# A change to a kernel

A Trainium2 kernel in raw Bass. Each change is traced through the code before it is run; then its result is given, and at the end why.

## The inputs

From the reference program:

~~~python
D_MODEL = 1024
BATCH = 1
SEQ = 256
DEPTH = 2
CHUNK = 64
Q_BLOCK = 128
PLE_DIM = 256
MLA_HEADS = 16
MLA_Q_LORA = D_MODEL // 2
MLA_KV_LORA = D_MODEL // 4
MLA_NOPE = 128
MLA_ROPE = 64
MLA_V = 128
ROPE_THETA = 10000.0
GLA_HEADS = 4
GLA_QK = D_MODEL // 2
GLA_VD = D_MODEL
GLA_DK = GLA_QK // GLA_HEADS
GLA_DV = GLA_VD // GLA_HEADS
GLA_GATE_RANK = 16
GLA_TAU = 16.0
D_FF = 2816
CONV_W = 3
N_MLA = (DEPTH + 1) // 2
N_GLA = DEPTH // 2
DN_ALPHA = (2 * DEPTH) ** 0.25
DN_BETA = (8 * DEPTH) ** -0.25
EPS = 1e-5
NEG_INF = -1e30
N_META = 16
N_A = DEPTH // 2
N_B = DEPTH - N_A
N_HEADS = 8
HEAD_DIM = D_MODEL // N_HEADS
CONV_WIDTH = 3
BLOCK = 128
PAD = (-N_META) % BLOCK
LN_EPS = 1e-5
DEEPNORM_ALPHA = (2 * DEPTH) ** 0.25
DEEPNORM_BETA = (8 * DEPTH) ** -0.25
NEG_INF_2 = -1e30
_drawn_inputs = setup_inputs
def setup_inputs(seed=0):
    out = dict(first_inputs(seed))
    for name, value in second_inputs(seed + 1).items():
        if name != "x":
            out[name + "_2"] = value
    return out
def setup_inputs(seed=0):
    import zlib
    import numpy as np
    out = dict(_drawn_inputs(seed))
    spreads = {}
    factors = {'mla_q_norm': 8.0,
     'mla_kv_norm': 8.0,
     'mla_w_uk': 2.784,
     'gla_b_a': 5.992,
     'gla_o_norm': 33.534,
     'ln1_g': 3.667,
     'ln1_b': 3.928,
     'ln2_g': 3.893,
     'ln2_b': 3.982,
     'ffn_conv_b': 8.0,
     'ple_b_gate': 54.844,
     'f_bias_2': 60.552}
    for name, (base, spread) in spreads.items():
        noise = np.random.default_rng([zlib.crc32(name.encode()), seed]).standard_normal(out[name].shape)
        drawn = base * np.exp(spread * noise) if base else spread * noise
        out[name] = __import__('jax').numpy.asarray(drawn.astype(out[name].dtype))
    for name, factor in factors.items():
        out[name] = (out[name] * factor).astype(out[name].dtype)
    return out
~~~

## The kernel

This version passes the check below. Parts that the changes do not touch are left out, as marked.

~~~python
from contextlib import ExitStack
import numpy as np
import concourse.bass as bass
from concourse import mybir
F32 = mybir.dt.float32
F32R = mybir.dt.float32r
I32 = mybir.dt.int32
ALU = mybir.AluOpType
ACT = mybir.ActivationFunctionType
AX_X = mybir.AxisListType.X
P = 128
D = 1024
KD = D // P
SEQ = 256
META = 16
# ... lines 16 to 18 left out
NF = FF // P
UNIT = 8 * P
RING = 4
CHUNK = 64
ALPHA = 4 ** 0.25
EPS = 1e-5
NEG = -1e30
MLA_SCALE = 192 ** -0.5
# ... lines 27 to 31 left out
PHASES = [("mla_in", 7)]
# ... lines 33 to 40 left out
BASE = {}
UNITS = 0
for _name, _n in PHASES:
    BASE[_name] = UNITS
    UNITS += _n
LN = {"mla": 0, "ffn0": 1, "gla": 2, "ffn1": 3, "ffn2": 4, "conv": 5, "ffn3": 6, "ffn4": 7, "att": 8, "ffn5": 9}
X_SPLIT = {}
for _i, _s in enumerate(["init", "ln0", "ln1", "ple0", "ln2", "ln3", "ple1", "ln4", "ln5", "ln6", "ln7", "ln8"]):
    X_SPLIT[_s] = 8 * _i
H_SPLIT = {}
# ... lines 51 to 53 left out
    H_SPLIT[_s] = _c
# ... lines 55 to 58 left out
COL = {}
# ... lines 60 to 70 left out
    return slice(0, T) if f in (2, 3) else TOK
def build(nc, stream, xT, metaT, pT, pos, params, consts, causal, wa2, out):
    ctx = ExitStack()
    with ctx:
# ... lines 75 to 87 left out
        h_hi = sb("h_hi", [P, NF, T], F32R)
        h_lo = sb("h_lo", [P, NF, T], F32R)
# ... lines 90 to 97 left out
        ones = sb("ones", [P, P])
        cols = sb("cols", [P, 60])
# ... lines 100 to 102 left out
        ps = ctx.enter_context(nc.psum_tensor("ps", [P, 8, 512], F32))
# ... lines 104 to 132 left out
        g_osq = view(work, 4096, 8, SEQ)
        g_mu = view(work, 3072, 4, SEQ)
        g_var = view(work, 6144, 4, SEQ)
# ... lines 136 to 146 left out
        g_o = view(yf, 0, 8, SEQ)
# ... lines 148 to 157 left out
        mask_m = view(tmp, 1024, 384)
        posf = view(tmp, 1408, SEQ)
        posi = view(tmp, 1664, SEQ).bitcast(I32)
        sm_m = view(tmp, 1408, 2, 384)
# ... lines 162 to 171 left out
        mask_a = view(tmp, 544, 416)
        sm_a = view(tmp, 960, 2, 416)
        pt_a = view(tmp, 1792, 2, 384)
        ptm_a = view(tmp, 2560, 2, SEQ)
        cq_col = view(cols, 44, 2, 8)
# ... lines 177 to 184 left out
        x_split = sem("x_split")
        meta_split = sem("meta_split")
        h_hi_ready = sem("h_hi_ready")
        h_split = sem("h_split")
        act_step = sem("act_step")
        dve_step = sem("dve_step")
# ... lines 191 to 220 left out
        scores = sem("scores")
        maxed = sem("maxed")
        exped = sem("exped")
        probs = sem("probs")
        turned = sem("turned")
        turned_sb = sem("turned_sb")
        mixed = sem("mixed")
# ... lines 228 to 250 left out
        upd_ready = sem("upd_ready")
        state_ready = sem("state_ready")
        go_ready = sem("go_ready")
        go_copied = sem("go_copied")
        go_sq = sem("go_sq")
        go_sums = sem("go_sums")
        go_mean = sem("go_mean")
        go_var = sem("go_var")
        go_std = sem("go_std")
# ... lines 260 to 262 left out
        go_sub = sem("go_sub")
        go_mul = sem("go_mul")
# ... lines 265 to 278 left out
        def each_unit(eng, phase, body, n=None, first=0):
            n = n or dict(PHASES)[phase]
            base = BASE[phase] + first
            turns = n // RING - (base + n + RING > UNITS)
            if turns < 2:
                turns = 0
            else:
                with eng.Fori(0, turns) as it:
                    for r in range(RING):
                        body(base + RING * it + r, (base + r) % RING, RING * it + r, 2 * it + r // 2, r)
            for i in range(RING * turns, n):
                body(base + i, (base + i) % RING, i, i // 2, i % RING)
# ... lines 291 to 311 left out
        def _(act):
# ... lines 313 to 319 left out
            steps = [0]
            def link(ins):
                steps[0] += 1
                ins.then_inc(act_step, 1)
                act.wait_ge(act_step, steps[0])
            def squares(k, tiles, cols):
                for n in tiles:
                    act.wait_ge(y_ready, KD * k + n + 1)
                    nc.scalar.activation(sq[:, n, cols], y[:, n, cols], ACT.Square).then_inc(sq_ready, 1)
            cell = [0]
            def spare(func):
                at = cell[0]
                cell[0] += 1
                nc.scalar.activation(idle[0:1, at:at + 1], ones1[0:1, 0:1], func)
            def warm(func):
                spare(func)
            def hold():
                spare(ACT.Copy)
            def layer_norm(k, cols):
                n_cols = cols.stop - cols.start
                warm(ACT.Sqrt)
                act.wait_ge(stats_ready, k + 1)
                nc.scalar.activation(var[:, cols], ps[:, 6, 0:n_cols], ACT.Square, scale=1.0 / D).then_inc(meansq_ready, 1)
                nc.scalar.activation(mu[:, cols], ps[:, 6, 0:n_cols], ACT.Copy, scale=1.0 / D).then_inc(mean_ready, 1)
                act.wait_ge(var_ready, k + 1)
                nc.scalar.activation(var[:, cols], var[:, cols], ACT.Sqrt).then_inc(std_ready, 1)
                for n in range(KD):
                    act.wait_ge(normed, KD * k + n + 1)
                    nc.scalar.activation(x[:, n, cols], y[:, n, cols], ACT.Identity, scale=pcol("ln_g", KD * k + n),
                                         bias=pcol("ln_b", KD * k + n)).then_inc(x_ready, 1)
# ... lines 350 to 365 stand in the diff
                        if a - first >= 2:
                            act.wait_ge(mixed, a - 1)
                        nc.scalar.activation(pt[:, a % 2, :], ps[:, 6 + a % 2, 0:384], ACT.Copy).then_inc(turned_sb, 1)
                        if ptm is not None:
                            nc.scalar.activation(ptm[0:META, a % 2, :], ps[0:META, 2 + a % 2, 0:SEQ],
                                                 ACT.Copy).then_inc(turned_sb, 1)
                    if t >= 2:
                        a = first + t - 2
                        act.wait_ge(mixed, a + 1)
                        nc.scalar.activation(h_hi[:, h_base + t - 2, TOK], ps[:, a % 2, 0:SEQ], ACT.Copy).then_inc(h_hi_ready, 1)
            def ffn(f):
# ... lines 377 to 379 left out
                def up(u, slot, i, j, r):
                    jb = r // 2
                    if conv:
# ... lines 383 to 385 left out
                        nc.scalar.activation(tap[:, jb, 0:n_cols], ps[:, slot, 0:n_cols], ACT.Identity,
                                             scale=par[:, bass.ds(COL["conv_w"] + (3 * f + 2) * 2 * NF + i, 1)],
                                             bias=par[:, bass.ds(COL["conv_b"] + f * 2 * NF + i, 1)]).then_inc(done, 1)
# ... lines 389 to 413 left out
            def projected(l, i):
                u = BASE[f"proj{l}"] + i
                act.wait_ge(unit_done, u + 1)
                for b in range(2):
                    two = pp[:, 4 * i + 2 * b:4 * i + 2 * b + 2, :].rearrange("p a b -> p (a b)")
                    nc.scalar.activation(two, ps[:, 4 + b, :], ACT.Copy).then_inc(pp_copied, 1)
                hi(u + RING, u % RING)
            def embedding(l):
                u = BASE[f"gate{l}"]
                for n in range(KD):
                    slot = (u + n) % RING
                    act.wait_ge(unit_done, u + n + 1)
                    nc.scalar.activation(f_act[:, n % 2, 0:SEQ], ps[:, slot, 0:SEQ], ACT.Sigmoid,
                                         bias=pcol("ple_b", KD * l + n)).then_inc(sig_ready, 1)
# ... lines 428 to 463 left out
            for n in range(7):
                act.wait_ge(unit_done, u + n + 1)
                if n < 6:
                    nc.scalar.activation(c_raw[:, n, :], ps[:, (u + n) % RING, 0:SEQ], ACT.Copy).then_inc(c_copied, 1)
                    nc.scalar.activation(c_sq[:, n, :], ps[:, (u + n) % RING, 0:SEQ], ACT.Square).then_inc(c_copied, 1)
                else:
                    nc.scalar.activation(kr_raw, ps[:, (u + n) % RING, 0:SEQ], ACT.Copy).then_inc(c_copied, 1)
                hi(u + n + RING, (u + n) % RING)
            act.wait_ge(c_var, 2)
            nc.scalar.activation(c_rstd, c_rstd, ACT.Sqrt).then_inc(c_std, 1)
            for n in range(6):
# ... lines 475 to 481 stand in the diff
                        act.wait_ge(unit_done, u + 1)
                        if what == "qn":
                            nc.scalar.activation(qn[:, 2 * i:2 * i + 2, :].rearrange("p a b -> p (a b)"), ps[:, slot, :],
                                                 ACT.Copy).then_inc(q_copied, 1)
                        elif what == "qr":
                            nc.scalar.activation(qr_raw[:, 2 * i:2 * i + 2, :].rearrange("p a b -> p (a b)"),
                                                 ps[:, slot, :], ACT.Copy).then_inc(qr_copied, 1)
                        elif what == "kn":
                            for b, bank in enumerate((slot, 6 + i)):
                                nc.scalar.activation(
                                    kn[:, 4 * i + 2 * b:4 * i + 2 * b + 2, :].rearrange("p a b -> p (a b)"),
                                    ps[:, bank, :], ACT.Copy).then_inc(k_copied, 1)
                        else:
                            for m, bank in enumerate((slot, 6 + i)):
# ... lines 496 to 510 left out
            nc.scalar.activation(g_aT[0:32, :], ps[0:32, u % RING, 0:SEQ], ACT.Identity,
                                 bias=ccol("one16")[0:32, :]).then_inc(aT_ready, 1)
# ... lines 513 to 525 left out
            nc.scalar.activation(g_t, g_t, ACT.Ln, bias=1.0).then_inc(ln_ready, 1)
# ... lines 527 to 532 left out
            for m in range(2):
                nc.scalar.activation(g_ed[:, m, :], ps[:, 6 + m, :], ACT.Exp, scale=1.0 / GLA_TAU).then_inc(ed_ready, 1)
            act.wait_ge(tot_ready, 1)
            nc.scalar.activation(g_dec.rearrange("p a b -> p (a b)"), ps[:, 4, 0:16], ACT.Exp,
# ... lines 537 to 544 left out
                act.wait_ge(unit_done, u + 1)
                nc.scalar.activation(g_q[:, i, :], ps[:, u % RING, 0:SEQ], ACT.Copy, scale=GLA_SCALE).then_inc(gq_copied, 1)
                hi(u + RING, u % RING)
            for n in range(8):
                u = BASE["gla_r"] + n
# ... lines 550 to 571 stand in the diff
            plain("gla_o", LN["gla"], TOK)
            layer_norm(LN["gla"], TOK)
            load_p(1)
            ffn(1)
            projected(1, 0)
# ... lines 577 to 580 left out
            layer_norm(LN["ffn2"], slice(0, T))
            for i in range(24):
# ... lines 583 to 587 left out
                if i % 3 == 2:
                    act.wait_ge(hc_ready, n + 1)
                    nc.scalar.activation(h_hi[:, n, :], f_h[:, n % 2, :], ACT.Copy).then_inc(h_hi_ready, 1)
# ... lines 591 to 607 left out
            act.wait_ge(unit_done, u + 1)
            nc.scalar.activation(f_z[0:8, :], ps[0:8, u % RING, 0:T], ACT.Identity, bias=pcol("f_bias")[0:8, :]).then_inc(f_logit, 1)
            link(nc.scalar.activation(f_t[0:8, :], ps[0:8, u % RING, 0:T], ACT.Abs, bias=pcol("f_bias")[0:8, :]))
            link(nc.scalar.activation(f_t[0:8, :], f_t[0:8, :], ACT.Exp, scale=-1.0))
            nc.scalar.activation(f_t[0:8, :], f_t[0:8, :], ACT.Ln, bias=1.0).then_inc(f_ln, 1)
# ... lines 613 to 624 stand in the diff
            ffn(5)
            layer_norm(LN["ffn5"], TOK)
        @block.gpsimd
        def _(pool):
            steps = [0]
            def sums(k, tiles, cw):
                for n in range(1, tiles):
                    pool.wait_ge(y_ready, KD * k + n + 1)
                    pool.wait_ge(sq_ready, KD * k + n + 1)
                    last = n == tiles - 1
                    for acc, src in ((acc1, y), (acc2, sq)):
                        first = src[:, 0, cw] if n == 1 else acc[:, cw]
                        ins = nc.gpsimd.tensor_tensor(acc[:, cw], first, src[:, n, cw], ALU.add)
                        ins.then_inc(sums_ready if last else pool_step, 1)
                    if not last:
# ... lines 640 to 645 stand in the diff
            def lo(u, slot):
                if isinstance(u, int) and u >= UNITS:
                    return
                dve.wait_ge(w_hi_ready, u + 1)
                nc.vector.tensor_tensor(w_lo[:, slot, :], raw[:, slot, :], w_hi[:, slot, :].bitcast(F32),
                                        ALU.subtract).then_inc(w_lo_ready, 1)
            def lo_next(u):
                lo(u + RING, u % RING)
            steps = [0]
            def link(*ins):
                steps[0] += 1
                ins[-1].then_inc(dve_step, 1)
                dve.wait_ge(dve_step, steps[0])
            def residual(k, n, bank, cw):
                nc.vector.scalar_tensor_tensor(y[:, n, cw], x[:, n, cw], ALPHA, ps[:, bank, 0:cw.stop - cw.start],
                                               ALU.mult, ALU.add).then_inc(y_ready, 1)
            def layer_norm(k, cw, split):
# ... lines 663 to 666 left out
                nc.vector.tensor_scalar(var[:, cw], var[:, cw], 0.0, EPS, ALU.max, ALU.add).then_inc(var_ready, 1)
                def less_mean(n):
                    steps[0] += 1
                    nc.vector.tensor_tensor(y[:, n, cw], y[:, n, cw], mu[:, cw], ALU.subtract).then_inc(dve_step, 1)
# ... lines 671 to 674 left out
                link(nc.vector.reciprocal(var[:, cw], var[:, cw]))
                for n in range(KD + 1):
                    if n + 2 < KD:
                        less_mean(n + 2)
                    if n < KD:
                        dve.wait_ge(dve_step, steps[0] - min(2, KD - 1 - n))
                        nc.vector.tensor_tensor(y[:, n, cw], y[:, n, cw], var[:, cw], ALU.mult).then_inc(normed, 1)
                    if n >= 1 and k < 9:
                        m = n - 1
# ... lines 684 to 709 stand in the diff
                        dve.wait_ge(exped, 2 * a + 2)
                        link(nc.vector.reciprocal(cols[:, 8 + at:10 + at], cols[:, at + 2:at + 4]))
                        nc.vector.tensor_scalar(sm[:, a % 2, 0:w0], sm[:, a % 2, 0:w0], cols[:, 8 + at:9 + at], None, ALU.mult)
                        nc.vector.tensor_scalar(sm[:, a % 2, w0:w0 + w1], sm[:, a % 2, w0:w0 + w1],
                                                cols[:, 9 + at:10 + at], None, ALU.mult).then_inc(probs, 1)
                    if t >= 3:
                        n = h_tile + t - 3
                        dve.wait_ge(h_hi_ready, h_base + t - 2)
                        nc.vector.tensor_tensor(h_lo[:, n, TOK], ps[:, (first + t - 3) % 2, 0:SEQ], h_hi[:, n, TOK].bitcast(F32),
                                                ALU.subtract).then_inc(h_split, 1)
            def ffn(f):
# ... lines 721 to 724 left out
                def taps(t, jb, slot, i, dve_count):
                    w = COL["conv_w"] + 3 * f * 2 * NF
                    nc.vector.scalar_tensor_tensor(t[:, jb, 1:SEQ], ps[:, slot, 0:SEQ - 1],
                                                   par[:, bass.ds(w + 2 * NF + i, 1)], t[:, jb, 1:SEQ],
                                                   ALU.mult, ALU.add).then_inc(tapped, 1)
# ... lines 730 to 732 left out
                def up(u, slot, i, j, r):
# ... lines 734 to 742 left out
                    if conv:
# ... lines 744 to 747 left out
                        nc.vector.tensor_tensor(f_h[:, jb, 0:n_cols], f_tu[:, jb, 0:n_cols], f_act[:, jb, 0:n_cols],
                                                ALU.mult).then_inc(h_ready, 1)
                    else:
                        dve.wait_ge(unit_done, u + 1)
                        nc.vector.scalar_tensor_tensor(f_h[:, jb, 0:n_cols], ps[:, slot, 0:n_cols], 0.5,
                                                       f_act[:, jb, 0:n_cols], ALU.mult, ALU.mult).then_inc(h_ready, 1)
                    lo(u + RING, slot)
                    dve.wait_ge(h_hi_ready, base + j + 1)
                    nc.vector.tensor_tensor(h_lo[:, bass.ds(j, 1), cw], f_h[:, jb:jb + 1, 0:n_cols],
                                            h_hi[:, bass.ds(j, 1), cw].bitcast(F32), ALU.subtract).then_inc(h_split, 1)
# ... lines 758 to 772 left out
            def embedding(l):
# ... lines 774 to 776 left out
                for n in range(KD):
                    dve.wait_ge(sig_ready, KD * l + n + 1)
                    link(nc.vector.tensor_tensor(f_act[:, n % 2, 0:SEQ], f_act[:, n % 2, 0:SEQ], pp[:, n, :], ALU.mult))
                    nc.vector.tensor_tensor(x[:, n, TOK], x[:, n, TOK], f_act[:, n % 2, 0:SEQ], ALU.add).then_inc(px_ready, 1)
                    if n < KD - 1:
                        lo_next(u + n)
                    for m in ([n - 1] if 0 < n < KD - 1 else [n - 1, n] if n else []):
                        dve.wait_ge(x_hi_ready, X_SPLIT[f"ple{l}"] + m + 1)
                        nc.vector.tensor_tensor(b_lo[:, m, TOK], x[:, m, TOK], b_hi[:, m, TOK].bitcast(F32),
                                                ALU.subtract).then_inc(x_split, 1)
# ... lines 787 to 792 left out
            def split_p(l):
                for n in range(2):
                    dve.wait_ge(p_hi, 2 * l + n + 1)
                    nc.vector.tensor_tensor(b_lo[:, n, TOK], p_raw[:, n, :], b_hi[:, n, TOK].bitcast(F32),
                                            ALU.subtract).then_inc(p_split, 1)
            def plain(phase, k, cw, per=1):
                n_units = dict(PHASES)[phase]
# ... lines 800 to 806 left out
            nc.vector.memset(ones[:, :], 1.0).then_inc(zeroed, 1)
# ... lines 808 to 810 left out
            for n in range(KD):
                dve.wait_ge(x_hi_ready, n + 1)
                nc.vector.tensor_tensor(a_lo[:, n, TOK], x[:, n, TOK], a_hi[:, n, TOK].bitcast(F32),
                                        ALU.subtract).then_inc(x_split, 1)
# ... lines 815 to 837 left out
            nc.vector.tensor_tensor(b_lo[:, :, 0:META], x[:, :, 0:META], b_hi[:, :, 0:META].bitcast(F32),
                                    ALU.subtract).then_inc(meta_lo, 1)
# ... lines 840 to 843 left out
            nc.vector.tensor_scalar(c_rstd[:, 0, :], ps[:, 6, 0:SEQ], 1.0 / 512, EPS, ALU.mult, ALU.add).then_inc(c_var, 1)
            nc.vector.tensor_scalar(c_rstd[:, 1, :], ps[:, 6, SEQ:512], 1.0 / 256, EPS, ALU.mult, ALU.add).then_inc(c_var, 1)
            dve.wait_ge(c_std, 1)
            link(nc.vector.reciprocal(c_rstd[:, 0, :], c_rstd[:, 0, :]))
            for n in range(7):
                if n == 4:
                    link(nc.vector.reciprocal(c_rstd[:, 1, :], c_rstd[:, 1, :]))
                if n < 6:
                    g = pcol("q_norm", n) if n < 4 else pcol("kv_norm", n - 4)
                    nc.vector.scalar_tensor_tensor(c_raw[:, n, :], c_raw[:, n, :], g, c_rstd[:, n // 4, :],
                                                   ALU.mult, ALU.mult).then_inc(c_normed, 1)
                if n > 0:
                    dve.wait_ge(c_hi, n)
                    nc.vector.tensor_tensor(b_lo[:, n - 1, TOK], c_raw[:, n - 1, :], b_hi[:, n - 1, TOK].bitcast(F32),
                                            ALU.subtract).then_inc(c_split, 1)
# ... lines 859 to 862 left out
            link(nc.vector.tensor_tensor(qr_t[:, 0, :], ps[:, 7, 0:SEQ], sinT, ALU.mult))
            dve.wait_ge(zeroed, 3)
            nc.vector.tensor_tensor(krm[0:64, 0, :], kr_raw[0:64, :], qr_t[0:64, 0, :], ALU.add).then_inc(kr_ready, 1)
            nc.vector.tensor_tensor(krm[64:P, 1, :], kr_raw[64:P, :], qr_t[64:P, 0, :], ALU.add).then_inc(kr_ready, 1)
            for half in range(2):
                for i in range(4):
                    lo_next(BASE[f"mla_qn{half}"] + i)
                for i in range(2):
                    lo_next(BASE[f"mla_qr{half}"] + i)
                for i in range(2):
                    dve.wait_ge(qr_swapped, 2 * half + i + 1)
                    for n in (2 * i, 2 * i + 1):
                        at = (n % 2) * SEQ
# ... lines 876 to 884 stand in the diff
            ffn(0)
            lo_next(BASE["proj0"])
            layer_norm(LN["ffn0"], TOK, "ln1")
            embedding(0)
            for i in range(5):
                lo_next(BASE["gla_a"] + i)
            dve.wait_ge(ln_ready, 1)
            for m in range(2):
                nc.vector.scalar_tensor_tensor(g_la[:, m, :], ps[:, 6 + m, :], 0.0, g_t[:, m, :],
                                               ALU.min, ALU.subtract).then_inc(la_ready, 1)
            for i in range(4):
                lo_next(BASE["gla_v"] + i)
            dve.wait_ge(gk_copied, 2)
            dve.wait_ge(ed_ready, 2)
            nc.vector.tensor_tensor(g_k, g_k, g_ed, ALU.mult).then_inc(kdec_ready, 1)
            for i in range(8):
                lo_next(BASE["gla_v"] + 4 + i)
            for n in range(8):
                lo_next(BASE["gla_r"] + n)
                if n % 2 == 0:
# ... lines 905 to 907 left out
                    dve.wait_ge(upd_ready, c + 1)
                    for hd in range(4):
                        u_ps = ps[:, 4 + hd // 2, (hd % 2) * 256:(hd % 2 + 1) * 256]
                        if c == 0:
                            ins = nc.vector.tensor_copy(g_S[:, hd, :], u_ps)
                        else:
                            if hd == 0:
                                dve.wait_ge(go_ready, c)
                                dve.wait_ge(state_ready, c)
# ... lines 917 to 949 stand in the diff
            plain("gla_o", LN["gla"], TOK)
            layer_norm(LN["gla"], TOK, "ln2")
            ffn(1)
            lo_next(BASE["proj1"])
            layer_norm(LN["ffn1"], TOK, "ln3")
            embedding(1)
            ffn(2)
            layer_norm(LN["ffn2"], slice(0, T), "ln4")
            for n in range(8):
                u = BASE["conv_in"] + 3 * n
                nb = n % 2
                lo_next(u)
# ... lines 962 to 971 left out
                nc.vector.tensor_tensor(f_h[:, nb, :], ps[:, (u + 2) % RING, 0:T], f_tu[:, nb, :], ALU.mult).then_inc(hc_ready, 1)
                lo_next(u + 2)
                dve.wait_ge(h_hi_ready, H_SPLIT["conv"] + n + 1)
                nc.vector.tensor_tensor(h_lo[:, n, :], f_h[:, nb, :], h_hi[:, n, :].bitcast(F32),
                                        ALU.subtract).then_inc(h_split, 1)
# ... lines 977 to 986 left out
            lo_next(BASE["kv_f"])
# ... lines 988 to 991 left out
            link(nc.vector.scalar_tensor_tensor(f_z[0:8, :], f_z[0:8, :], 0.0, f_t[0:8, :], ALU.min, ALU.subtract))
            link(nc.vector.tensor_tensor_scan(cum_c[0:8, :], f_one[0:8, :], f_z[0:8, :], 0.0, ALU.mult, ALU.add))
            nc.vector.tensor_scalar(neg_c[0:8, :], cum_c[0:8, :], -1.0, None, ALU.mult).then_inc(c_ready, 1)
            ffn(4)
            layer_norm(LN["ffn4"], TOK, "ln7")
            for n in range(8):
                lo_next(BASE["att_q"] + n)
            dve.wait_ge(cq_ready, 1)
# ... lines 1000 to 1005 stand in the diff
            ffn(5)
            layer_norm(LN["ffn5"], TOK, None)
        @block.tensor
        def _(pe):
            def three(dst, wh, wl, xh, xl, first, last):
                nc.tensor.matmul(dst, wh, xh, start=first, stop=False, skip_group_check=True)
                nc.tensor.matmul(dst, wh, xl, start=False, stop=False, skip_group_check=True)
                return nc.tensor.matmul(dst, wl, xh, start=False, stop=last, skip_group_check=True)
            def tile(slot, t):
                return w_hi[:, slot, t * P:(t + 1) * P], w_lo[:, slot, t * P:(t + 1) * P]
            def keep_busy(n, bank=5):
                for _ in range(n):
                    nc.tensor.matmul(ps[:, bank, 0:P], ones[:, :], ones[:, :], start=True, stop=True, skip_group_check=True)
            def whole(cw, src_hi, src_lo):
                def body(u, slot, i, j, r):
                    pe.wait_ge(w_lo_ready, u + 1)
                    for k in range(KD):
                        ins = three(ps[:, slot, 0:cw.stop - cw.start], *tile(slot, k), src_hi[:, k, cw], src_lo[:, k, cw],
# ... lines 1024 to 1041 stand in the diff
                pe.wait_ge(sums_ready, 2 * k + 2)
                for bank, acc in ((6, acc1), (7, acc2)):
                    nc.tensor.matmul(ps[:, bank, 0:n_cols], ones[:, :], acc[:, cw], start=True, stop=False, skip_group_check=True)
                for n in range(pooled, KD):
                    for bank, src, ready in ((6, y, y_ready), (7, sq, sq_ready)):
                        pe.wait_ge(ready, KD * k + n + 1)
                        ins = nc.tensor.matmul(ps[:, bank, 0:n_cols], ones[:, :], src[:, n, cw], start=False,
                                               stop=n == KD - 1, skip_group_check=True)
                ins.then_inc(stats_ready, 1)
                keep_busy(busy)
            def ffn(f, src_hi, src_lo, x_stage):
# ... lines 1053 to 1056 left out
                for half in range(2):
                    bank = 4 * (1 - half)
                    def down(u, slot, i, j, r):
                        pe.wait_ge(w_lo_ready, u + 1)
                        if half == 0:
                            pe.wait_ge(h_split, base + 2 * i + 4)
# ... lines 1063 to 1070 left out
                    pe.wait_ge(h_split, base + (2 if half == 0 else NF))
# ... lines 1072 to 1079 left out
                    pe.wait_ge(h_split, base + NF)
                    for q in range(4):
                        for kk in range(2):
                            ins = three(ps[:, bank + q, 0:n_cols], *tile(u % RING, 4 * kk + q), h_hi[:, 20 + kk, cw],
                                        h_lo[:, 20 + kk, cw], False, kk == 1)
                        ins.then_inc(down_tile if q < 3 else unit_done, 1)
            def project(l, i):
# ... lines 1087 to 1090 left out
                if i:
                    pe.wait_ge(pp_copied, 4 * l + 2)
                for q in range(4):
                    dst = ps[:, 4 + q // 2, (q % 2) * SEQ:(q % 2 + 1) * SEQ]
                    for k in range(2):
# ... lines 1096 to 1103 stand in the diff
                    a = first + t
                    pe.wait_ge(turned_sb, per(t))
                    if t >= 2:
                        pe.wait_ge(h_split, h_base + t - 1)
                    v0, v1, v_meta = value(t)
                    nc.tensor.matmul(ps[:, a % 2, 0:SEQ], v0, pt[:, a % 2, 0:SEQ], start=True, stop=False,
                                     skip_group_check=True)
                    ins = nc.tensor.matmul(ps[:, a % 2, P:SEQ], v1, pt[:, a % 2, SEQ:384], start=False, stop=ptm is None,
                                           skip_group_check=True)
                    if ptm is not None:
                        ins = nc.tensor.matmul(ps[:, a % 2, 0:SEQ], v_meta, ptm[0:META, a % 2, :], start=False, stop=True,
                                               skip_group_check=True)
                    ins.then_inc(mixed, 1)
                for t in range(n_heads):
                    a = first + t
                    if t + 2 < n_heads:
                        pe.wait_ge(maxed, a + 1)
                        scores_of(t + 2, 4 + a % 2).then_inc(scores, 1)
# ... lines 1122 to 1132 left out
                    ins.then_inc(turned, 1)
# ... lines 1134 to 1142 left out
            for n in range(6):
                at = 0 if n < 4 else SEQ
                pe.wait_ge(c_copied, 2 * n + 2)
                ins = nc.tensor.matmul(ps[:, 6, at:at + SEQ], ones[:, :], c_sq[:, n, :], start=n in (0, 4), stop=n in (3, 5),
                                       skip_group_check=True)
# ... lines 1148 to 1152 left out
            for half in range(2):
                pe.wait_ge(c_split, 6)
                if half:
                    pe.wait_ge(h_split, H_SPLIT["mla"] + 8)
# ... lines 1157 to 1178 left out
                for i in range(2):
                    u = BASE[f"mla_kn{half}"] + i
                    pe.wait_ge(w_lo_ready, u + 1)
                    for q in range(4):
                        bank = u % RING if q < 2 else 6 + i
# ... lines 1184 to 1187 left out
                def mla_scores(t, bank):
                    for b, at, width in ((0, 0, P), (1, P, SEQ)):
                        block_q = slice(b * P, (b + 1) * P)
                        dst = ps[:, bank, at:at + width]
                        nc.tensor.matmul(dst, qn[:, t, block_q], kn[:, t, 0:width], start=True, stop=False,
                                         skip_group_check=True)
                        ins = nc.tensor.matmul(dst, qr[:, t // 2, block_q], krm[:, t % 2, 0:width], start=False, stop=True,
                                               skip_group_check=True)
# ... lines 1196 to 1199 left out
                for t in range(2):
                    mla_scores(t, 4 + t).then_inc(scores, 1)
# ... lines 1202 to 1216 left out
            pe.wait_ge(h_split, H_SPLIT["ffn0"])
# ... lines 1218 to 1234 left out
            pe.wait_ge(x_split, X_SPLIT["ln2"])
# ... lines 1236 to 1274 left out
            for n in range(8):
# ... lines 1276 to 1279 left out
                if n % 2 == 0:
                    if c > 0:
                        pe.wait_ge(state_ready, c)
                    for hd in range(4):
                        ins = nc.tensor.matmul(ps[:, 4 + hd // 2, (hd % 2) * 256:(hd % 2 + 1) * 256],
                                               g_k[rows, m, hd * P:(hd + 1) * P], g_v[rows, m, hd * 256:(hd + 1) * 256],
                                               start=True, stop=True, skip_group_check=True)
                    ins.then_inc(upd_ready, 1)
                else:
                    pe.wait_ge(state_ready, c + 1)
                    if c >= 2:
                        pe.wait_ge(go_copied, c - 1)
                    for t in range(8):
                        ins = nc.tensor.matmul(ps[:, 6 + c % 2, t * CHUNK:(t + 1) * CHUNK],
                                               g_S[:, t // 2, (t % 2) * P:(t % 2 + 1) * P],
                                               g_q[:, t // 2, CHUNK * c:CHUNK * (c + 1)], start=True, stop=True,
# ... lines 1296 to 1308 stand in the diff
            stats(LN["ffn1"], TOK, 4, 0)
            project(1, 1)
            keep_busy(12, (BASE["gate1"] + 3) % RING)
            stream_product("gate1", TOK, a_hi, a_lo, "ln3")
            pe.wait_ge(meta_lo, 1)
            ffn(2, b_hi, b_lo, "ple1")
            stats(LN["ffn2"], slice(0, T), 4)
            stream_product("conv_in", slice(0, T), a_hi, a_lo, "ln4")
            wide("conv_out", slice(0, T), LN["conv"], H_SPLIT["ffn3"])
            ffn(3, a_hi, a_lo, "ln5")
            stats(LN["ffn3"], slice(0, T), 4)
            stream_product("kv_k", slice(0, T), a_hi, a_lo, "ln6")
# ... lines 1321 to 1347 left out
            def att_scores(t, bank):
                for b, at, width in ((0, 0, META + P), (1, META + P, T)):
                    dst = ps[:, bank, at:at + width]
                    nc.tensor.matmul(dst, a_q[:, t, b * P:(b + 1) * P], k_sh[:, t, 0:width], start=True, stop=False,
                                     skip_group_check=True)
                    ins = nc.tensor.matmul(dst, ident[0:8, t:t + 1].to_broadcast([8, P]), neg_c[0:8, 0:width],
                                           start=False, stop=True, skip_group_check=True)
                return ins
            for t in range(2):
                att_scores(t, 4 + t).then_inc(scores, 1)
            attention(16, 8, H_SPLIT["att"], att_scores, pt_a, ptm_a,
                      lambda a: (sm_a[:, a % 2, 0:144], sm_a[:, a % 2, 144:416]),
# ... lines 1360 to 1365 stand in the diff
def _tiles(w):
    k, n = w.shape
    return w.reshape(k // P, P, n // P, P).transpose(2, 0, 1, 3)
def _units(tiles):
    return tiles.reshape(-1, 8, P, P).transpose(0, 2, 1, 3).reshape(-1, P, UNIT)
# ... lines 1371 to 1381 left out
    for half in (slice(0, 8), slice(8, 16)):
# ... lines 1383 to 1440 left out
def _constants():
# ... lines 1442 to 1454 left out
    first = np.where(np.arange(META + P)[None, :] <= META + q, 0.0, NEG)
# ... lines 1456 to 1483 left out
~~~

## The check

Each version is built for the chip and then run in the instruction-level simulator with its race detector on. The run must end, and the outputs must be finite and agree with the reference within bounds. A version can fail by a data race, a semaphore race, a deadlock, NaN or inf, wrong values, a read of memory that it has not written, or a refusal by the build. The simulator fills memory that was never written with NaN and refuses most reads of bytes that still belong to an earlier tile. The race detector takes semaphore waits and drains, with what follows from them, as order. Queue order serves between TensorE's matmuls and transposes, except in the row-tile case below; on another engine it does not order a compute instruction's write after an earlier compute instruction's read, whatever the distance. It also counts as data races, when nothing orders them, two engines on one PSUM bank and 32-partition quadrant, reads included; two matmuls from different row tiles of one tiling mode into one bank and quadrant; and two Pool instructions in which different Q7 cores both read or both write the same 16 partitions, the cores being counted from each operand's start partition. A wait on an engine's compute instruction covers its earlier compute instructions. Most reads of SBUF or PSUM bytes last written under another tensor's name are refused, padding included.

## Change 1, to the kernel above

~~~diff
--- before.py
+++ after.py
@@ -350,16 +350,17 @@
                     if k < 9:
                         nc.scalar.activation(a_hi[:, n, cols], y[:, n, cols], ACT.Identity, scale=pcol("ln_g", KD * k + n),
                                              bias=pcol("ln_b", KD * k + n)).then_inc(x_hi_ready, 1)
+            def exponentials(a, w0, w1, sm):
+                at = 4 * (a % 2)
+                act.wait_ge(maxed, a + 1)
+                for b, part in ((0, slice(0, w0)), (1, slice(w0, w0 + w1))):
+                    nc.scalar.activation(sm[:, a % 2, part], sm[:, a % 2, part], ACT.Exp,
+                                         bias=cols[:, at + b:at + b + 1],
+                                         accum_out=cols[:, at + 2 + b:at + 3 + b]).then_inc(exped, 1)
             def attention(first, n_heads, h_base, w0, w1, sm, pt, ptm):
                 for t in range(n_heads + 2):
-                    if t < n_heads:
-                        a = first + t
-                        at = 4 * (a % 2)
-                        act.wait_ge(maxed, a + 1)
-                        for b, part in ((0, slice(0, w0)), (1, slice(w0, w0 + w1))):
-                            nc.scalar.activation(sm[:, a % 2, part], sm[:, a % 2, part], ACT.Exp,
-                                                 bias=cols[:, at + b:at + b + 1],
-                                                 accum_out=cols[:, at + 2 + b:at + 3 + b]).then_inc(exped, 1)
+                    if 2 <= t < n_heads:
+                        exponentials(first + t, w0, w1, sm)
                     if 0 < t <= n_heads:
                         a = first + t - 1
                         act.wait_ge(turned, a + 1)
@@ -475,7 +476,11 @@
                 act.wait_ge(c_normed, n + 1)
                 nc.scalar.activation(b_hi[:, n, TOK], c_raw[:, n, :], ACT.Copy).then_inc(c_hi, 1)
             for half in range(2):
+                warm(ACT.Exp)
                 for phase, n, what in (("mla_qn", 4, "qn"), ("mla_qr", 2, "qr"), ("mla_kn", 2, "kn"), ("mla_v", 2, "v")):
+                    if what == "v":
+                        for t in range(2):
+                            exponentials(8 * half + t, 128, 256, sm_m)
                     for i in range(n):
                         u = BASE[f"{phase}{half}"] + i
                         slot = u % RING
@@ -550,22 +555,27 @@
                 act.wait_ge(unit_done, u + 1)
                 nc.scalar.activation(g_rs[:, n, :], ps[:, u % RING, 0:SEQ], ACT.Silu).then_inc(gr_ready, 1)
                 hi(u + RING, u % RING)
+                if n == 7:
+                    warm(ACT.Sqrt)
+                    act.wait_ge(upd_ready, 4)
+                    act.wait_ge(go_copied, 3)
+                    nc.scalar.activation(g_osq[:, :, 0:3 * CHUNK], g_o[:, :, 0:3 * CHUNK], ACT.Square).then_inc(go_sq, 1)
                 if n % 2 == 1:
                     c = n // 2
                     act.wait_ge(go_ready, c + 1)
                     nc.scalar.activation(g_o[:, :, CHUNK * c:CHUNK * (c + 1)],
                                          ps[:, 6 + c % 2, :].rearrange("p (a b) -> p a b", a=8), ACT.Copy).then_inc(go_copied, 1)
             act.wait_ge(go_copied, 4)
-            nc.scalar.activation(g_osq, g_o, ACT.Square).then_inc(go_sq, 1)
-            act.wait_ge(go_sums, 1)
+            nc.scalar.activation(g_osq[:, :, 3 * CHUNK:], g_o[:, :, 3 * CHUNK:], ACT.Square).then_inc(go_sq, 1)
             for b in range(2):
+                act.wait_ge(go_sums, b + 1)
                 two = slice(2 * b, 2 * b + 2)
                 nc.scalar.activation(g_mu[:, two, :].rearrange("p a b -> p (a b)"), ps[:, 4 + b, :], ACT.Copy,
                                      scale=1.0 / 256).then_inc(go_mean, 1)
                 nc.scalar.activation(g_var[:, two, :].rearrange("p a b -> p (a b)"), ps[:, 4 + b, :], ACT.Square,
                                      scale=1.0 / 256).then_inc(go_mean, 1)
-            act.wait_ge(go_var, 1)
-            nc.scalar.activation(g_var, g_var, ACT.Sqrt).then_inc(go_std, 1)
+                act.wait_ge(go_var, b + 1)
+                nc.scalar.activation(g_var[:, two, :], g_var[:, two, :], ACT.Sqrt).then_inc(go_std, 1)
             for t in range(8):
                 act.wait_ge(go_h, t + 1)
                 nc.scalar.activation(h_hi[:, t, TOK], g_h[:, t % 2, :], ACT.Copy).then_inc(h_hi_ready, 1)
@@ -613,12 +623,15 @@
             hi(u + RING, u % RING)
             ffn(4)
             layer_norm(LN["ffn4"], TOK)
+            warm(ACT.Exp)
             act.dma_start(mask_a, causal).then_inc(in_causal, 16)
             for n in range(8):
                 u = BASE["att_q"] + n
                 act.wait_ge(unit_done, u + 1)
                 nc.scalar.activation(a_q[:, n, :], ps[:, u % RING, 0:SEQ], ACT.Copy, scale=ATT_SCALE).then_inc(aq_copied, 1)
                 hi(u + RING, u % RING)
+            for t in range(2):
+                exponentials(16 + t, 144, 272, sm_a)
             attention(16, 8, 0, 144, 272, sm_a, pt_a, ptm_a)
             plain("att_o", LN["att"], TOK)
             layer_norm(LN["att"], TOK)
@@ -640,6 +653,12 @@
                         steps[0] += 2
                         pool.wait_ge(pool_step, steps[0])
             for name, k in LN.items():
+                if name == "gla":
+                    pool.wait_ge(go_sq, 2)
+                    for t in range(8):
+                        if t % 4 == 0:
+                            pool.wait_ge(go_mean, t // 2 + 1)
+                        nc.gpsimd.tensor_tensor(g_o[:, t, :], g_o[:, t, :], g_mu[:, t // 2, :], ALU.subtract).then_inc(go_sub, 1)
                 sums(k, 4 if name.startswith("ffn") else 6, cols_of[name])
         @block.vector
         def _(dve):
@@ -684,26 +703,28 @@
                         dve.wait_ge(x_hi_ready, X_SPLIT[split] + m + 1)
                         nc.vector.tensor_tensor(a_lo[:, m, cw], x[:, m, cw], a_hi[:, m, cw].bitcast(F32),
                                                 ALU.subtract).then_inc(x_split, 1)
+            def masked(t, first, w0, w1, sm, mask, mla):
+                a = first + t
+                at, bank = 4 * (a % 2), 4 + a % 2
+                dve.wait_ge(scores, a + 1)
+                if t >= 2:
+                    dve.wait_ge(turned, a - 1)
+                if mla:
+                    link(nc.vector.scalar_tensor_tensor(sm[:, a % 2, :], ps[:, bank, 0:w0 + w1], MLA_SCALE, mask,
+                                                        ALU.mult, ALU.add))
+                else:
+                    nc.vector.scalar_tensor_tensor(sm[:, a % 2, 0:w0], ps[:, bank, 0:w0],
+                                                   cq_col[:, 0, t:t + 1], mask[:, 0:w0], ALU.add, ALU.add)
+                    link(nc.vector.scalar_tensor_tensor(sm[:, a % 2, w0:w0 + w1], ps[:, bank, w0:w0 + w1],
+                                                        cq_col[:, 1, t:t + 1], mask[:, w0:w0 + w1],
+                                                        ALU.add, ALU.add))
+                nc.vector.tensor_reduce(cols[:, at:at + 1], sm[:, a % 2, 0:w0], AX_X, ALU.max, negate=True)
+                nc.vector.tensor_reduce(cols[:, at + 1:at + 2], sm[:, a % 2, w0:w0 + w1], AX_X, ALU.max,
+                                        negate=True).then_inc(maxed, 1)
             def attention(first, n_heads, h_base, h_tile, w0, w1, sm, mask, mla):
-                for t in range(n_heads + 3):
-                    if t < n_heads:
-                        a = first + t
-                        at, bank = 4 * (a % 2), 4 + a % 2
-                        dve.wait_ge(scores, a + 1)
-                        if t >= 2:
-                            dve.wait_ge(turned, a - 1)
-                        if mla:
-                            link(nc.vector.scalar_tensor_tensor(sm[:, a % 2, :], ps[:, bank, 0:w0 + w1], MLA_SCALE, mask,
-                                                                ALU.mult, ALU.add))
-                        else:
-                            nc.vector.scalar_tensor_tensor(sm[:, a % 2, 0:w0], ps[:, bank, 0:w0],
-                                                           cq_col[:, 0, t:t + 1], mask[:, 0:w0], ALU.add, ALU.add)
-                            link(nc.vector.scalar_tensor_tensor(sm[:, a % 2, w0:w0 + w1], ps[:, bank, w0:w0 + w1],
-                                                                cq_col[:, 1, t:t + 1], mask[:, w0:w0 + w1],
-                                                                ALU.add, ALU.add))
-                        nc.vector.tensor_reduce(cols[:, at:at + 1], sm[:, a % 2, 0:w0], AX_X, ALU.max, negate=True)
-                        nc.vector.tensor_reduce(cols[:, at + 1:at + 2], sm[:, a % 2, w0:w0 + w1], AX_X, ALU.max,
-                                                negate=True).then_inc(maxed, 1)
+                for t in range(1, n_heads + 3):
+                    if 2 <= t < n_heads:
+                        masked(t, first, w0, w1, sm, mask, mla)
                     if 0 < t <= n_heads:
                         a = first + t - 1
                         at = 4 * (a % 2)
@@ -876,9 +897,12 @@
                         nc.vector.tensor_tensor(qr_t[:, n, :], ps[:, 4 + i, at:at + SEQ], sinT, ALU.mult)
                         link(nc.vector.tensor_tensor(qr[:, n, :], qr_raw[:, n, :], cosT, ALU.mult))
                         nc.vector.tensor_tensor(qr[:, n, :], qr[:, n, :], qr_t[:, n, :], ALU.add).then_inc(qr_ready, 1)
-                for phase in (f"mla_kn{half}", f"mla_v{half}"):
-                    for i in range(2):
-                        lo_next(BASE[phase] + i)
+                for i in range(2):
+                    lo_next(BASE[f"mla_kn{half}"] + i)
+                for t in range(2):
+                    masked(t, 8 * half, 128, 256, sm_m, mask_m, True)
+                for i in range(2):
+                    lo_next(BASE[f"mla_v{half}"] + i)
                 attention(8 * half, 8, H_SPLIT["mla"] + 8 * half, 8 * half, 128, 256, sm_m, mask_m, True)
             plain("mla_o", LN["mla"], TOK, 2)
             layer_norm(LN["mla"], TOK, "ln0")
@@ -917,33 +941,32 @@
                             ins = nc.vector.scalar_tensor_tensor(g_S[:, hd, :], g_S[:, hd, :], g_dec[:, hd, c:c + 1],
                                                                  u_ps, ALU.mult, ALU.add)
                     ins.then_inc(state_ready, 1)
-            dve.wait_ge(go_mean, 4)
-            for b in range(2):
+            def head_var(b):
+                dve.wait_ge(go_mean, 2 * b + 2)
                 two = g_var[:, 2 * b:2 * b + 2, :].rearrange("p a b -> p (a b)")
-                nc.vector.scalar_tensor_tensor(two, ps[:, 6 + b, :], 1.0 / 256, two, ALU.mult, ALU.subtract).then_inc(dve_step, 1)
-            steps[0] += 2
-            dve.wait_ge(dve_step, steps[0])
-            nc.vector.tensor_scalar(g_var, g_var, 0.0, EPS, ALU.max, ALU.add).then_inc(go_var, 1)
-            dve.wait_ge(go_std, 1)
-            link(nc.vector.reciprocal(g_var, g_var))
-            dve.wait_ge(go_copied, 4)
+                link(nc.vector.scalar_tensor_tensor(two, ps[:, 6 + b, :], 1.0 / 256, two, ALU.mult, ALU.subtract))
+                nc.vector.tensor_scalar(two, two, 0.0, EPS, ALU.max, ALU.add).then_inc(go_var, 1)
+            def head_rstd(hd):
+                dve.wait_ge(go_std, hd // 2 + 1)
+                link(nc.vector.reciprocal(g_var[:, hd, :], g_var[:, hd, :]))
+            head_var(0)
+            head_rstd(0)
+            head_var(1)
             dve.wait_ge(gr_ready, 8)
-            for t in range(8 + 4):
-                if t < 8:
-                    nc.vector.tensor_tensor(g_o[:, t, :], g_o[:, t, :], g_mu[:, t // 2, :], ALU.subtract).then_inc(go_sub, 1)
-                if 0 <= t - 1 < 8:
-                    n = t - 1
+            for hd in range(4):
+                tiles = (2 * hd, 2 * hd + 1)
+                for n in tiles:
                     dve.wait_ge(go_sub, n + 1)
-                    nc.vector.tensor_tensor(g_o[:, n, :], g_o[:, n, :], g_var[:, n // 2, :], ALU.mult).then_inc(go_mul, 1)
-                if 0 <= t - 2 < 8:
-                    n = t - 2
+                    nc.vector.tensor_tensor(g_o[:, n, :], g_o[:, n, :], g_var[:, hd, :], ALU.mult).then_inc(go_mul, 1)
+                for n in tiles:
                     dve.wait_ge(go_mul, n + 1)
                     if n >= 2:
                         dve.wait_ge(h_split, H_SPLIT["gla"] + n - 1)
                     nc.vector.scalar_tensor_tensor(g_h[:, n % 2, :], g_o[:, n, :], pcol("o_norm", n), g_rs[:, n, :],
                                                    ALU.mult, ALU.mult).then_inc(go_h, 1)
-                if 0 <= t - 3 < 8:
-                    n = t - 3
+                if hd < 3:
+                    head_rstd(hd + 1)
+                for n in tiles:
                     dve.wait_ge(h_hi_ready, H_SPLIT["gla"] + n + 1)
                     nc.vector.tensor_tensor(h_lo[:, n, TOK], g_h[:, n % 2, :], h_hi[:, n, TOK].bitcast(F32),
                                             ALU.subtract).then_inc(h_split, 1)
@@ -1000,6 +1023,8 @@
             nc.vector.tensor_copy(cq_col.rearrange("p a b -> p (a b)"), ps[:, 4, 0:16]).then_inc(cq_copied, 1)
             dve.wait_ge(cq_copied, 1)
             dve.wait_ge(in_causal, 16)
+            for t in range(2):
+                masked(t, 16, 144, 272, sm_a, mask_a, False)
             attention(16, 8, H_SPLIT["att"], 0, 144, 272, sm_a, mask_a, False)
             plain("att_o", LN["att"], TOK)
             layer_norm(LN["att"], TOK, "ln8")
@@ -1024,18 +1049,18 @@
                                     k == 0, k == KD - 1)
                     ins.then_inc(unit_done, 1)
                 return body
-            def opening(phase, cw, src_hi, src_lo, x_count, n_units=3):
+            def opening(phase, cw, src_hi, src_lo, split, count, n_units):
                 base = BASE[phase]
                 pe.wait_ge(w_lo_ready, base + n_units)
                 for k in range(KD):
-                    pe.wait_ge(x_split, x_count + k + 1)
+                    pe.wait_ge(split, count + k + 1)
                     for u in range(base, base + n_units):
                         ins = three(ps[:, u % RING, 0:cw.stop - cw.start], *tile(u % RING, k), src_hi[:, k, cw],
                                     src_lo[:, k, cw], k == 0, k == KD - 1)
                         if k == KD - 1:
                             ins.then_inc(unit_done, 1)
             def stream_product(phase, cw, src_hi, src_lo, x_stage, n_units=3):
-                opening(phase, cw, src_hi, src_lo, X_SPLIT[x_stage], n_units)
+                opening(phase, cw, src_hi, src_lo, x_split, X_SPLIT[x_stage], n_units)
                 each_unit(pe, phase, whole(cw, src_hi, src_lo), dict(PHASES)[phase] - n_units, n_units)
             def stats(k, cw, pooled, busy=24):
                 n_cols = cw.stop - cw.start
@@ -1096,8 +1121,8 @@
                         ins = three(dst, *tile(slot, 2 * q + k), b_hi[:, k, TOK], b_lo[:, k, TOK], k == 0, k == 1)
                 ins.then_inc(unit_done, 1)
             def wide(phase, cw, k, h_count):
-                pe.wait_ge(h_split, h_count)
-                each_unit(pe, phase, whole(cw, h_hi, h_lo))
+                opening(phase, cw, h_hi, h_lo, h_split, h_count - KD, 4)
+                each_unit(pe, phase, whole(cw, h_hi, h_lo), dict(PHASES)[phase] - 4, 4)
                 stats(k, cw, 6)
             def attention(first, n_heads, h_base, scores_of, pt, ptm, p_of, value, per, meanwhile=None):
                 def mix(t):
@@ -1296,13 +1321,16 @@
                                                skip_group_check=True)
                     ins.then_inc(go_ready, 1)
             pe.wait_ge(go_copied, 4)
-            pe.wait_ge(go_sq, 1)
-            for bank, src in ((4, g_o), (6, g_osq)):
-                for hd in range(4):
-                    for v in range(2):
-                        ins = nc.tensor.matmul(ps[:, bank + hd // 2, (hd % 2) * 256:(hd % 2 + 1) * 256], ones[:, :],
-                                               src[:, 2 * hd + v, :], start=v == 0, stop=v == 1, skip_group_check=True)
-            ins.then_inc(go_sums, 1)
+            pe.wait_ge(go_sq, 2)
+            for b in range(2):
+                for bank, src in ((4 + b, g_o), (6 + b, g_osq)):
+                    for hd in (0, 1):
+                        for v in range(2):
+                            ins = nc.tensor.matmul(ps[:, bank, hd * 256:(hd + 1) * 256], ones[:, :],
+                                                   src[:, 4 * b + 2 * hd + v, :], start=v == 0, stop=v == 1,
+                                                   skip_group_check=True)
+                ins.then_inc(go_sums, 1)
+            keep_busy(24, (BASE["gla_o"] + 3) % RING)
             wide("gla_o", TOK, LN["gla"], H_SPLIT["ffn1"])
             ffn(1, a_hi, a_lo, "ln2")
             project(1, 0)
@@ -1360,6 +1388,7 @@
                       lambda t: (v_sh[:, 1, t * P:(t + 1) * P], v_sh[:, 2, t * P:(t + 1) * P],
                                  v_sh[0:META, 0, t * P:(t + 1) * P]),
                       lambda t: 16 + 2 * (t + 1))
+            pe.wait_ge(h_split, H_SPLIT["ffn5"])
             wide("att_o", TOK, LN["att"], H_SPLIT["ffn5"])
             ffn(5, a_hi, a_lo, "ln8")
             stats(LN["ffn5"], TOK, 4, 0)
~~~

### Trace

1. Hunks in order.
- H1, ACT: Exp moves into `exponentials`; `attention` keeps t ≥ 2. `sm`, `cols`, `maxed`, `exped`.
- H2, ACT: `warm(ACT.Exp)` per half; heads 0, 1 exponentiated before the `mla_v` copies.
- H3, ACT: `g_osq` Square split in two (`go_sq` to 2); `go_sums`, `go_var`, `go_std` per b; one more `warm`.
- H4, ACT: `warm`, early exponentials for a = 16, 17.
- H5, Pool: takes over `g_o -= g_mu`; waits `go_sq`, `go_mean`; increments `go_sub`.
- H6, H7, H9, DVE: `masked` extracted; heads 0, 1 run early; banks 4, 5.
- H8, DVE: `head_var`, `head_rstd`, loop per head; banks 6, 7, `g_var`, `g_h`.
- H10, H11, PE: `wide` opens four units, waiting per tile on `h_split`.
- H12, PE: sums per b into banks 4+b, 6+b; `keep_busy` into ring slot (gla_o+3)%4.
- H13, PE: full `h_split` wait before `att_o`.

2. Early MLA softmax, deadlock? ACT now waits `maxed` 1, 2 before copying the v units. DVE's `masked` waits `scores` 1, 2 before `lo_next(mla_v)`. PE must therefore issue `mla_scores` without needing the v copies. The kn loop is printed at 1179, `mla_scores` is defined at 1188 and issued at 1200. The lines that place PE's v units and the waits before the scores (1157–1178, 1184–1187, 1196–1199, 1202–1216) are left out, so no cycle can be shown.

3. Weights for v. `lo_next(kn+i)` is `lo(kn+i+4)`. The lo halves of the v units (kn+2, kn+3) come from `lo_next(mla_qr+i)`, which DVE issues earlier. The delayed `lo_next(mla_v+i)` waits `w_hi_ready` from ACT's `hi`, after ACT's exponentials, which need only `maxed`. That chain runs forward.

4. `sm`/`cols` reuse with t < 2 in half 1 (a = 8, 9). The `turned` wait is skipped for t < 2, as the extracted text shows. `masked(0, 8)` follows `scores` 9. PE issues that after `h_split, H_SPLIT["mla"] + 8`, and so after the transposes of a = 7. DVE's own reciprocal reads of `cols` precede the `h_split` increments, which cover them. In the loop: t = 1 does probs a = 8 (`exped` 18); t = 2 does `masked` a = 10 (`turned` 9), then probs a = 9. The order from t = 2 on is as before. Closed by the `scores` wait.

5. Late attention. DVE's two `masked` calls follow `cq_copied` and `in_causal`. ACT's exponentials follow the att_q copies that PE's scores need. Banks 4, 5 keep the same writers and readers, and no new cycle appears.

6. First Square at n = 7. It writes `g_osq` = work[4096:6144] and reads `g_o` columns 0:192 after `go_copied` 3. `upd_ready` 4 covers PE's last reads of `g_k`, `g_v`. DVE's c = 3 state update and PE's c = 3 reads of `g_S`, `g_q` are not covered by it, but the views of those tensors are left out. PE issues upd c = 3 at n = 6 after `state_ready` 3, needing nothing later from ACT. The three new `warm` calls use three more `idle` cells, whose size is left out.

7. Pool's write of `g_o`. For t = 0..3 it waits `go_sq` 2 and `go_mean` 1; for t = 4..7 `go_mean` 4//2+1 = 3. `go_mean` 1 follows `go_sums` 1, which covers PE's reads of `g_o[0..3]` and writes `g_mu[0:2]`. `go_mean` 3 follows `go_sums` 2 and covers tiles 4..7. All operands are SBUF and start at partition 0, so each Q7 core stays on its own 16 partitions. Ordered.

8. Layout: `g_mu` = work[3072:4096], `g_osq` = work[4096:6144], `g_var` = work[6144:7168]. These are disjoint, so ACT's b = 0 writes do not hit PE's b = 1 reads.

9. Banks 4+b, 6+b. ACT reads bank 4 while PE writes 5 and 7. DVE `head_var(0)` reads bank 6 after `go_mean` 2. PE's write of bank 6 follows `go_copied` 4, and its write of bank 4 follows `state_ready` 4. In each bank the hd = 0 group finishes before hd = 1 starts. The Trainium skill, PSUM — Partial Sum Buffer, says a start clears bits, not data, so the first sum survives.

10. DVE `g_var` chain. `head_var(0)` gives `go_var` 1, ACT Sqrt gives `go_std` 1, and `head_rstd(0)` runs. ACT b = 1 gives `go_mean` 4 without waiting on DVE beyond `go_var` 1; then `head_var(1)`. Reciprocals run for hd 0, then 1, 2, 3 through `head_rstd(hd + 1)`, waiting `go_std` 1, 1, 2, 2. Each is linked before its use. Values match the old per-element formula.

11. `g_h` reuse. With G = `H_SPLIT["gla"]`, hd = 1 writes n = 2 after `h_split` G+1 and n = 3 after G+2. Both were incremented in hd = 0's last loop, each after `h_hi_ready`, which covers ACT's read. At hd = 3, n = 7 waits G+6, issued in hd = 2. ACT's `go_h` waits are met before DVE waits `h_hi_ready`. No cycle.

12. `keep_busy(24, (BASE["gla_o"] + 3) % RING)`. gla_r has 8 units and `hi(u + RING, …)` chains it to the next phase. With gla_o = gla_r + 8, the slot is (gla_r+11)%4 = (gla_r+7)%4, read by ACT's Silu at n = 7. That Silu precedes the `go_copied` 4 increment, which PE waited on. Unit gla_o+3 later starts with `start=True`, in PE queue order.

13. `wide` with four opening units. It waits `w_lo_ready` base+4, supplied by the previous phase's last four `lo_next`. For gla_o these precede `head_var`. Tile k waits `h_count - 8 + k + 1`; k = 0 gives G+1 and k = 7 gives `H_SPLIT["ffn1"]`, assuming ffn1 = gla + 8, which DVE's eight increments support. The four groups use banks 0..3, one each.

14. Ring banks at the opening, now written after the first split rather than the last.
- gla_o: ACT's reads ended before `go_copied` 4.
- att_o: `mix` banks 0, 1 and `ptm` banks 2, 3 are covered by the H13 wait.
- conv_out: with C = conv_in, the opening first waits `w_lo_ready` C+28, i.e. `lo(C+27)` = `lo_next(u + 2)` at n = 7 (u = C+21). On DVE this follows the `f_h` multiply that reads bank (u+2)%4, so all DVE bank reads of conv_in are covered. ACT's reads at n = 7 (583–587) are left out; `w_hi_ready` C+28 comes from ACT's `hi` after unit C+23.
- Whether mla_o uses `wide` is not printed.

15. Remaining units. `each_unit(…, n - 4, 4)` with 8 units gives n = 4, turns ≤ 1, unrolled. Unit base+4 reuses bank base%4 after `w_lo_ready` base+5, which comes from DVE `plain` (lines left out), by the same `lo(u + RING)` chain.

16. Weighing. No printed line shows a race, a cycle or a wrong count. The open places include the v-unit order on PE, the aliasing of `g_osq` and the size of `idle`, all in omitted lines. The riskiest new accesses are PE's early writes to banks 0..3 at conv_out, closed by `pe.wait_ge(w_lo_ready, base + n_units)`, and Pool's write of `g_o`, closed by `pool.wait_ge(go_mean, t // 2 + 1)`. A pass is expected.

Verdict before the run: it passes the check (chance of passing: 66 in 100).

### Result

The version passed the check.

## Why change 1 passed

A near version failed with a data race:

~~~text
PsumBankConflict: PSUM bank conflict (core 0): Activation READ(ps) and the earlier PE WRITE(ps) both use PSUM bank 0, partitions 0-31, and nothing orders them: the earlier instruction is PE instruction #12070 and engine Activation is only synchronized with PE instructions through #12061.
Prior Instruction I-13661 :  PE Matmult out=[dt.float32@ps_set:[[4096, 128], [1, 256]]] in=[dt.float32r@h_hi_set+16:[[5984, 128], [1, 256]], dt.float32r@w_lo_set:[[4096, 128], [1, 128]]] start_tensor_calc=False stop_tensor_calc=False tile_size=(128, 128) tile_position=(0, 0) 
[cut]
~~~

From that version to this one:

~~~diff
--- before.py
+++ after.py
@@ -1389,4 +1389,5 @@
                                  v_sh[0:META, 0, t * P:(t + 1) * P]),
                       lambda t: 16 + 2 * (t + 1))
+            pe.wait_ge(h_split, H_SPLIT["ffn5"])
             wide("att_o", TOK, LN["att"], H_SPLIT["ffn5"])
             ffn(5, a_hi, a_lo, "ln8")
~~~

The riskiest place is the new opening of `wide`: it writes banks 0 to 3 after `pe.wait_ge(split, count + k + 1)` at k = 0, where the old `wide` began with `pe.wait_ge(h_split, h_count)`. At `att_o` those banks hold attention results. ACT copies `ps[:, a % 2, 0:SEQ]` into `h_hi` after `act.wait_ge(mixed, a + 1)`, and DVE then reads the same bank for `h_lo`. With first = 16, head 6 (a = 22) uses bank 0 and head 7 (a = 23) uses bank 1.

Without the added line, PE has waited only for heads 0 to 5 (`h_base + t - 1` at t = 7). The message fits: a PE matmul on `h_hi` and `w_lo`, 256 columns, against an Activation read of bank 0; the message is cut before the read, and the only printed ACT read of bank 0 that these waits leave uncovered is the copy of head 6.

`pe.wait_ge(h_split, H_SPLIT["ffn5"])` restores the old wait. The last split follows `h_hi_ready` of head 7, so all ACT and DVE reads of these banks precede the opening.

The rule comes from the message and from the Trainium skill, PSUM — Partial Sum Buffer: two engines on one bank and quadrant need an order between them, and where their accesses collide, reads mostly return wrong data. On a chip: not run.

The trace in hindsight. The forecast was right. Step 14 decided it: the `mix` banks 0, 1 and `ptm` banks 2, 3 are covered by the wait before `att_o`, which the near version's conflict on bank 0 confirms. It gave this one line, and step 16 named conv_out and Pool's `g_o` write as riskiest instead.

Step 6 miscounts: `warm(ACT.Exp)` inside `for half in range(2):` runs twice, so the three new `warm` lines use four more `idle` cells, not three. 

Steps 2, 6, 14 (conv_out ACT reads, mla_o) and 15 rested on left-out lines; steps 12 and 13 assumed gla_o = gla_r + 8 and ffn1 = gla + 8. The pass settles the size of `idle` and, for the simulator only, the v-unit order and the `g_osq` aliasing.

To carry over. When one wait for a whole stage becomes per-tile waits ahead of matmuls, list for every caller the last ACT and DVE readers of the PSUM banks that the first matmuls write, and check that a remaining wait covers them.
